# A change to a kernel

A Trainium2 kernel in raw Bass. Each change is traced through the code before it is run; then its result is given, and at the end why.

## The inputs

From the reference program:

~~~python
D_MODEL = 1024
BATCH = 1
SEQ = 512
DEPTH = 1
DEC_BATCH = 1
DEC_SEQ = 32
PAST_LEN = 128
CHUNK = 64
SSM_WIDTH = D_MODEL // 2
SSM_GROUP = 16
SSM_GROUPS = SSM_WIDTH // SSM_GROUP
SSM_STATE = 64
DT_MIN = 1e-3
DT_MAX = 1e-1
POOL_WIDTH = D_MODEL // 2
POOL_WINDOWS = (2, 4, 8, 16)
POOL_GROUPS = len(POOL_WINDOWS)
POOL_GROUP_IN = POOL_WIDTH // POOL_GROUPS
POOL_GROUP_OUT = D_MODEL // POOL_GROUPS
POOL_HIST = max(POOL_WINDOWS) - 1
N_BRANCHES = 2
IN_WIDTH = SSM_WIDTH + POOL_WIDTH + N_BRANCHES * D_MODEL
N_EXPERT_GROUPS = 4
EXPERTS_PER_GROUP = 8
N_EXPERTS = N_EXPERT_GROUPS * EXPERTS_PER_GROUP
TOP_K_INNER = 2
D_EXPERT = D_MODEL // 2
EPS = 1e-6
kernel_name = 'hybrid_s5_pool_hmoe_stream_step'
~~~

The reference program's inputs, by name, type and shape:

~~~text
x_prompt: float32 [1, 512, 1024]
x_sample: float32 [1, 32, 1024]
state_ssm_re: float32 [1, 1, 32, 64]
state_ssm_im: float32 [1, 1, 32, 64]
cache_pool: float32 [1, 1, 15, 512]
g_mix: float32 [1, 1024]
w_in: float32 [1, 1024, 3072]
ssm_a_re: float32 [1, 32, 64]
ssm_a_im: float32 [1, 32, 64]
ssm_log_dt: float32 [1, 32]
ssm_b_re: float32 [1, 32, 64, 16]
ssm_b_im: float32 [1, 32, 64, 16]
ssm_c_re: float32 [1, 32, 16, 64]
ssm_c_im: float32 [1, 32, 16, 64]
ssm_d: float32 [1, 32, 16]
w_glu_a: float32 [1, 512, 1024]
w_glu_b: float32 [1, 512, 1024]
pool_w: float32 [1, 4, 128, 256]
pool_scale: float32 [1, 1024]
w_out: float32 [1, 1024, 1024]
g_ffn: float32 [1, 1024]
w_router_group: float32 [1, 1024, 4]
w_router_expert: float32 [1, 1024, 4, 8]
w_exp_gate: float32 [1, 32, 1024, 512]
w_exp_up: float32 [1, 32, 1024, 512]
w_exp_down: float32 [1, 32, 512, 1024]
g_final: float32 [1024]
~~~

## The kernel

This version passes the check below. Parts that the changes do not touch are left out, as marked.

~~~python
from contextlib import ExitStack
import concourse.bass as bass
from concourse import mybir
ALU = mybir.AluOpType
ACT = mybir.ActivationFunctionType
F32 = mybir.dt.float32
I32 = mybir.dt.int32
X = mybir.AxisListType.X
P = 128
D = 1024
SEQ, DEC = 512, 32
NT = SEQ + DEC
# ... lines 13 to 19 stand in the diff
L = 8
NC = NT // L
PC = SEQ // L
G, N, Q = 32, 64, 16
NJ = G // 2
HIST = 15
WINDOWS = (2, 4, 8, 16)
NE, EG, EI = 32, 4, 8
F = 512
TILE = 64
EXTRA = (NT + TILE - 1) // TILE - 1
EPS = 1e-6
BIG = 3.0e38
NOV = NE * EXTRA * TILE
SKIP = 16384
HALF = NT // 2
SLOT = 4096
UPW = HIST + SEQ + HIST + DEC
# ... lines 38 to 42 left out
O_F = O_D + 8 * NT
O_XNT = O_F + SLOT
O_SGS = O_XNT + KD * NT
O_XTOK = O_SGS + 8 * NT
O_GB = O_XTOK + TT * D
O_MISC = O_GB + D
O_USQ = O_MISC + 1728
O_V = O_USQ + G * NC
O_UT = O_V + 4 * NT
O_Z = O_UT + 4 * UPW
O_GC = O_Z + 4 * NT
# ... lines 54 to 57 left out
O_JUNK0 = O_D + 2 * D
O_PROD = O_D + 2 * D
# ... lines 60 to 65 left out
O_COS, O_SIN = O_XTOK + 4 * D, O_XTOK + 5 * D
# ... lines 67 to 69 left out
O_WIN = O_D + 5 * NT
O_HISTROWS = O_USQ + D
O_X2T = O_GC
O_XG, O_XGT, O_GU, O_YSB = O_XTOK + SLOT, O_GB, O_GC, O_GC + D
O_H = (O_XNT + SLOT, O_SGS + SLOT)
RING = (0, SLOT, O_D, O_F, O_SGS, O_USQ, O_UT, 2 * SLOT, O_CPOW, O_XNT, O_XTOK)
# ... lines 76 to 78 left out
NP = NE // 2
M_ID, M_PAR, M_HIST, M_PW, M_A4, M_TMP, M_SS, M_FIN, M_TRI, M_INV, M_MASK, M_EB = (
# ... lines 81 to 94 left out
def encoder_step(nc, a, out):
    ctx = ExitStack()
    with ctx:
        arena = ctx.enter_context(nc.sbuf_tensor("arena", [P, END], F32))
        ps = ctx.enter_context(nc.psum_tensor("ps", [P, 8, 512], F32))
        x2_rows = nc.dram_tensor("x2_rows", (NT, D), F32).ap()
        y_parts = nc.dram_tensor("y_parts", (4 * NT, F), F32).ap()
        ov_rows = nc.dram_tensor("ov_rows", (NOV, 4), F32).ap()
        kd = nc.dram_tensor("k_taps", (P, 512), F32).ap()
        def sem(name):
            return ctx.enter_context(nc.semaphore(name))
        def at(offset, words, rows=P, row0=0):
            return arena[row0:row0 + rows, offset:offset + words]
        def misc(offset, words, rows=P, row0=0):
            return at(O_MISC + offset, words, rows, row0)
# ... lines 110 to 117 left out
        a4 = misc(M_A4, 64).rearrange("p (j o i) -> p j o i", j=NJ, o=2)
        ss, rstd = misc(M_SS, TT), misc(M_SS + 8, TT)
        ss2 = misc(M_SS + 25, TT)
        fin_cols = misc(M_FIN, 64)
        inv = misc(M_INV, 60).rearrange("p (g c) -> p g c", g=4)
        diag16 = misc(M_MASK, 16)
        ones = misc(M_ONES, P)
        x_tok = at(O_XTOK, TT * D).rearrange("p (i d) -> p i d", i=TT)
        g_b = at(O_GB, D)
        xn_t = at(O_XNT, KD * NT).rearrange("p (k t) -> p k t", k=KD)
        sgs = at(O_SGS, 8 * NT).rearrange("p (m t) -> p m t", m=8)
        sgp = at(O_SGP, 8 * NT).rearrange("p (m t) -> p m t", m=8)
        m_t = at(O_MT, 8 * NT).rearrange("p (m t) -> p m t", m=8)
        u_t = at(O_UT, 4 * NT).rearrange("p (m t) -> p m t", m=4)
        up_t = at(O_UPT, 4 * UPW).rearrange("p (g c) -> p g c", g=4)
        z_t = at(O_Z, 4 * NT).rearrange("p (g t) -> p g t", g=4)
# ... lines 134 to 136 left out
        vs = misc(M_TMP + 96, NJ * 2 * SC).rearrange("p (j r c) -> p j r c", j=NJ, r=2)
# ... lines 138 to 146 left out
        g_t = at(O_GT, 4 * NT).rearrange("p (b t) -> p b t", b=4)
        pool_w = at(O_POOLW, D)
# ... lines 149 to 158 left out
        zeros = at(O_Z, D)
        xn_row = [at(O_XROW, D), at(O_XROW + D, D)]
        junk0 = at(O_JUNK0, D)
        scan_tmp = misc(M_TMP, 64).rearrange("p (j o i) -> p j o i", j=NJ, o=2)
        scan_red = misc(M_TMP + 64, 32).rearrange("p (j o) -> p j o", j=NJ)
        sig_b = [at(O_TEMP + n * NT, NT) for n in range(2)]
        t1 = [at(O_TEMP + (2 + n) * NT, NT) for n in range(2)]
        t2 = [at(O_TEMP + (4 + n) * NT, NT) for n in range(2)]
# ... lines 167 to 170 left out
        x2_t = [at(O_X2T + n * D, D).rearrange("p (k t) -> p k t", k=KD) for n in range(2)]
        junk1 = at(O_GB, D)
        ring = [at(o, SLOT) for o in RING]
        xg = at(O_XG, D)
        xg_t = at(O_XGT, D).rearrange("p (k t) -> p k t", k=KD)
        gu_rows = [at(O_GU + n * F, F) for n in range(2)]
        h = [at(o, 4 * TILE).rearrange("p (k t) -> p k t", k=4) for o in O_H]
        y_sb = [at(O_YSB + n * F, F) for n in range(2)]
        x2_end = [ring[9][:, i * D:(i + 1) * D] for i in range(4)] + [ring[8][:, 0:D]]
# ... lines 180 to 185 stand in the diff
            words = 1
            for n in shape:
                words *= n
            free = [x for x in places if x[1] - x[0] >= words][0]
            ap = at(free[0], words)
            free[0] += words
            if len(shape) == 2:
                return ap.rearrange("p (a b) -> p a b", a=shape[0])
            if len(shape) == 3:
                return ap.rearrange("p (a b c) -> p a b c", a=shape[0], b=shape[1])
            if len(shape) == 4:
                return ap.rearrange("p (a b c d) -> p a b c d", a=shape[0], b=shape[1], c=shape[2])
            return ap
        slot_hot = [small(2, P) for _ in range(2)]
        onehot = small(TT, 2, NE)
        g_x = at(O_CPOW + SLOT, KD)
        places[1][0] += KD
        slot_id = [small(2, NE) for _ in range(2)]
        slot_val = [small(2, 2 * NE) for _ in range(2)]
        slot_no, prefer, ebase = small(2, TILE), small(NE), small(NE)
        row_no = small(TT, 2)
        half_less_1, skip_row = small(1), small(1)
        lgt, gh, lem, hot = small(36), small(EG), small(EG, EI), small(NE)
        g_max, g_best, m_1, m_2, best = (small(1) for _ in range(5))
        neg_g, neg_1, exps, e_sum, e_2 = small(1), small(1), small(EG), small(1), small(1)
        chosen, before = [small(NE) for _ in range(2)], small(NE)
        rank_mul, rank = small(2, NE), small(TT, 2)
        weight = small(TT, 2)
        unused, ids = small(NE), small(NE)
        y_row, x_row = small(NE).bitcast(I32), small(NP).bitcast(I32)
        slot_w = small(2, NE)
        counts = small(NE)
# ... lines 218 to 223 stand in the diff
        table = at(O_WR, NE * EXTRA + 8)[0:1].bitcast(I32)
        x_in = [sem(f"x_in{i}") for i in range(TT)]
        x_again, hist_out = sem("x_again"), sem("hist_out")
        small_in, b_loaded, c_loaded = sem("small_in"), sem("b_loaded"), sem("c_loaded")
        dt_ready = sem("dt_ready")
        g_in, w_stream, pw_in, wr_in = sem("g_in"), [sem(f"w_stream{n}") for n in range(4)], sem("pool_w_in"), sem("router_w_in")
        consts, zero_ready, rows_zeroed = sem("consts"), sem("zero_ready"), sem("rows_zeroed")
        route_consts, wr_ready = sem("route_consts"), sem("router_w_scaled")
# ... lines 232 to 236 left out
        step_dve, step_pool, ss_ready = sem("step_dve"), sem("step_pool"), sem("ss_ready")
# ... lines 238 to 257 left out
        gu_done, gu_copied, gu_turned = sem("gate_up_done"), sem("gate_up_copied"), sem("gate_up_turned")
        silu_ready, h_ready, down_done, y_ready = sem("silu_ready"), sem("h_ready"), sem("down_done"), sem("y_ready")
        y_stored = [sem("y_stored0"), sem("y_stored1")]
        ov_x, ov_w, ov_y = sem("overflow_x_in"), sem("overflow_w_in"), sem("overflow_y_stored")
        ov_put, ov_in, ov_idx = sem("overflow_put"), sem("overflow_table_in"), sem("overflow_rows_ready")
# ... lines 263 to 269 stand in the diff
        def w_slot(s, k):
            return slot(s).rearrange("p (k n) -> p k n", k=k)
        def expert_w(e, kind):
            l = 3 * e + kind
            return ring[l % NS].rearrange("p (k n) -> p k n", k=4 if kind == 2 else KD), w_arr[l % NS], 16 * (l // NS + 1)
        def overflow(eng, body, first=None):
# ... lines 276 to 278 left out
            with eng.If(any_extra > 0):
                if first is not None:
                    first()
# ... lines 282 to 288 left out
        def _(sp):
            def x_rows_in(i):
                return a["x_prompt"][0, i * P:(i + 1) * P] if i < 4 else a["x_sample"][0]
            for i in range(TT):
                sp.dma_start(x_tok[:ROWS[i], i, :], x_rows_in(i)).then_inc(x_in[i], 16)
# ... lines 294 to 298 left out
            def stream_in(b):
                src, k, _ = stream[b]
                sp.dma_start(w_slot(b % 3, k), src).then_inc(w_stream[b % 3], 16)
# ... lines 302 to 313 left out
            for r, name in enumerate(("ssm_c_re", "ssm_c_im")):
# ... lines 315 to 320 left out
            for r, name in enumerate(("ssm_b_re", "ssm_b_im")):
# ... lines 322 to 330 left out
            for n, name in enumerate(("re_p", "im_p", "re_s", "im_s")):
# ... lines 332 to 336 left out
            for i in range(TT):
                sp.dma_start(x_tok[:ROWS[i], i, :], x_rows_in(i)).then_inc(x_again, 16)
            sp.dma_start(at(O_CPOW, SLOT).rearrange("p (k n) -> p k n", k=8), w_out[1]).then_inc(w_stream[3], 16)
            sp.wait_ge(emptied["act"], emptied_by("act", NUM["hist"]))
            for n, name in enumerate(("hist_p", "hist_s")):
# ... lines 342 to 346 left out
            def load(l):
                sp.dma_start(ring[l % NS], experts[l % 3][l // 3]).then_inc(w_arr[l % NS], 16)
# ... lines 349 to 361 left out
            def freed(l):
# ... lines 363 to 365 left out
                else:
                    sp.wait_ge(gu_done, e + 1)
# ... lines 368 to 370 left out
            for n, e in enumerate(range(NE - IN_PIECES, NE)):
# ... lines 372 to 374 left out
                for q in range(4):
                    part = slice(q * QUARTER, (q + 1) * QUARTER)
                    for l in (gate, up):
                        sp.dma_start(ring[l % NS][:, part], experts[l % 3][e][:, part]).then_inc(gate_up_in[n][q], 16)
                freed(down)
                for q in range(2):
                    part = slice(2 * q * QUARTER, 2 * (q + 1) * QUARTER)
                    sp.dma_start(ring[down % NS][:, part], experts[2][e][:, part]).then_inc(down_in[n][q], 16)
            sp.wait_ge(x2_stored, 16 * TT)
            sp.wait_ge(down_done, NE - 3)
            sp.dma_start(ring[9].rearrange("p (i d) -> p i d", i=4),
                         x2_rows[0:SEQ].rearrange("(i p) d -> p i d", p=P)).then_inc(x2_back, 16)
            sp.dma_start(x2_end[4][0:DEC], x2_rows[SEQ:NT]).then_inc(x2_back, 16)
            sp.dma_start(g_end, a["g_final"].rearrange("(o d) -> o d", o=1).to_broadcast((P, D))).then_inc(g_in, 16)
            sp.wait_ge(counts_ready, 1)
            def more(i, n):
                sp.wait_ge(ov_done, n)
                for kind in range(3):
                    src = experts[kind][bass.ds(i // EXTRA, 1)].rearrange("o p n -> (o p) n")
# ... lines 394 to 402 stand in the diff
                sp.wait_ge(final_ready, n + 1)
                dst = out["y_prompt"][0, i * P:(i + 1) * P] if i < 4 else out["y_sample"][0]
                sp.dma_start(dst, x2_end[i][:ROWS[i]]).then_inc(outs_done, 16)
# ... lines 406 to 408 left out
        def _(pool):
            done = [0]
            def step(ins):
                done[0] += 1
                ins.then_inc(step_pool, 1)
                pool.wait_ge(step_pool, done[0])
            step(pool.memset(ident, 0.0))
            pool.affine_select(out=ident, in_=ident, compare_op=ALU.not_equal, fill=1.0, base=0,
                               pattern=[[-1, P]], channel_multiplier=1).then_inc(consts, 1)
            step(pool.memset(diag16, 0.0))
            for g in range(8):
                step(pool.affine_select(out=diag16, in_=diag16, compare_op=ALU.not_equal, fill=1.0, base=-16 * g,
                                        pattern=[[-1, 16]], channel_multiplier=1))
            step(pool.memset(tri, 1.0))
            pool.memset(ones, 1.0)
            step(pool.affine_select(out=tri, in_=tri, compare_op=ALU.is_gt, fill=0.0, base=0,
                                    pattern=[[1, P]], channel_multiplier=-1))
            for gi, w in enumerate(WINDOWS):
                for c in range(HIST):
                    last = pool.memset(inv[:, gi, c:c + 1], 1.0 / min(w, c + 1))
            last.then_inc(consts, 1)
            pool.memset(zeros, 0.0).then_inc(zero_ready, 1)
# ... lines 431 to 436 stand in the diff
            psum_waits(pool, "v3")
            pool.memset(toep, 0.0).then_inc(toep_zero, 1)
            pool.wait_ge(toep_zero, 2)
# ... lines 440 to 442 left out
                for b in range(4):
                    pool.dma_start(dst[:, b, :, 16 * s:P], taps[:, b, :, 0:P - 16 * s]).then_inc(toep_in, 16)
            psum_waits(pool, "uc3")
# ... lines 446 to 451 stand in the diff
                pool.wait_ge(halo_ready, 2)
                src, span, n = up_t[:, gi, :], 1, 0
                while span < w:
                    dst = win[n % 2]
                    step(pool.tensor_tensor(dst[:, 2 * span - 1:UPW], src[:, 2 * span - 1:UPW],
                                            src[:, span - 1:UPW - span], ALU.add))
                    src, span, n = dst, 2 * span, n + 1
# ... lines 459 to 461 left out
                step(pool.tensor_scalar(z[:, SEQ:NT], src[:, 2 * HIST + SEQ:UPW], 1.0 / w, None, ALU.mult))
                step(pool.tensor_tensor(z[:, 0:SEQ], z[:, 0:SEQ], up_t[:, gi, HIST:HIST + SEQ], ALU.subtract))
                pool.tensor_tensor(z[:, SEQ:NT], z[:, SEQ:NT], up_t[:, gi, 2 * HIST + SEQ:UPW],
# ... lines 465 to 473 left out
            pool.iota(slot_no, pattern=[[0, 2], [1, TILE]], base=0, channel_multiplier=0,
                      allow_small_or_imprecise_dtypes=True)
            pool.iota(prefer, pattern=[[-1, NE]], base=NE, channel_multiplier=0, allow_small_or_imprecise_dtypes=True)
            pool.iota(ebase, pattern=[[EXTRA * TILE, NE]], base=0, channel_multiplier=0,
                      allow_small_or_imprecise_dtypes=True)
            pool.iota(row_no, pattern=[[4 * P, TT], [2, 2]], base=1, channel_multiplier=4,
# ... lines 480 to 485 stand in the diff
                pool.dma_start(x2_rows[i * P:i * P + ROWS[i]], x_tok[:ROWS[i], i, :]).then_inc(x2_stored, 16)
            def gather(j):
                pool.indirect_dma_start(
                    out=xg, out_offset=None, in_=x2_rows,
                    in_offset=bass.IndirectOffsetOnAxis(ap=x_row[:, j:j + 1], axis=0),
                    bounds_check=NT - 1, oob_is_err=False).then_inc(xg_in[j % 2], 16)
# ... lines 492 to 495 left out
            gather(1)
            for e in range(NE):
                j = e // 2 + 2
# ... lines 499 to 511 stand in the diff
                    for k in range(2):
                        pool.indirect_dma_start(
                            out=ov_rows, out_offset=bass.IndirectOffsetOnAxis(ap=ov_row[:ROWS[i], i, k:k + 1], axis=0),
                            in_=ov_entry[:ROWS[i], i, k, :], in_offset=None,
                            bounds_check=NOV - 1, oob_is_err=False).then_inc(ov_put, 16)
                pool.wait_ge(ov_put, 16 * 2 * TT)
            def more(i, n):
                for half in range(2):
                    pool.dma_start(ov_tab[half * TILE:(half + 1) * TILE], ov_rows[bass.ds(i * TILE, TILE), :]).then_inc(ov_in, 16)
                pool.wait_ge(ov_idx, n)
                pool.sem_inc(ov_seen, 1)
                pool.indirect_dma_start(
                    out=xg[0:TILE], out_offset=None, in_=x2_rows,
                    in_offset=bass.IndirectOffsetOnAxis(ap=ov_x_row[0:TILE], axis=0),
                    bounds_check=NT - 1, oob_is_err=False).then_inc(ov_x, 16)
                pool.wait_ge(y_ready, n + NE)
                pool.sem_inc(ov_seen, 1)
                pool.indirect_dma_start(
                    out=y_parts, out_offset=bass.IndirectOffsetOnAxis(ap=ov_y_row, axis=0),
                    in_=y_sb[0], in_offset=None, bounds_check=4 * NT - 1, oob_is_err=False).then_inc(ov_y, 16)
                pool.wait_ge(ov_y, n * 16)
                pool.sem_inc(ov_done, 1)
# ... lines 534 to 539 stand in the diff
                act.dma_start(dst, src).then_inc(s, 16)
            def emptying(ins):
                ins.then_inc(emptied["act"], 1)
            act.wait_ge(ss_ready, 1)
            act.activation(misc(M_SS + 24, 1), rstd[:, 0:1], ACT.Sqrt)
            load(g_b, a["g_mix"][0:1].to_broadcast((P, D)), g_in)
            def square(i):
# ... lines 547 to 549 left out
                act.activation(junk0[:ROWS[i]], x_tok[:ROWS[i], i, :], ACT.Square,
                               accum_out=ss[:ROWS[i], i:i + 1]).then_inc(squares, 1)
            def root_in(group):
                i, n = GROUPS[group]
                act.wait_ge(mean_sq, group + 1)
                act.activation(rstd[:, i:i + n], ss[:, i:i + n], ACT.Sqrt).then_inc(root, 1)
            def turned_in(i):
                psum_waits(act, f"xt{i}")
                r = ROWS[i]
# ... lines 559 to 621 left out
            def square(n, half):
                i = OUT_ORDER[n]
                act.wait_ge(x2_ready, 2 * n + half + 1)
                if n or half:
                    act.wait_ge(squares2, 2 * n + half)
                act.activation(junk1[:ROWS[i], half * F:(half + 1) * F], x_tok[:ROWS[i], i, half * F:(half + 1) * F],
                               ACT.Square, accum_out=(ss, ss2)[half][:ROWS[i], i:i + 1]).then_inc(squares2, 1)
            def turned_out(n, half):
                r = ROWS[OUT_ORDER[n]]
                act.wait_ge(x2_turned, 2 * n + half + 1)
                if n >= 2:
                    act.wait_ge(lg_done, n - 1)
                src = ps[:, 4 + half, :].rearrange("p (k t) -> p k t", k=4)
                act.activation(x2_t[n % 2][:, 4 * half:4 * half + 4, 0:r], src[:, :, 0:r], ACT.Copy).then_inc(x2t_ready, 1)
            def root_out(n):
                i = OUT_ORDER[n]
                act.wait_ge(mean2, n + 1)
                act.activation(rstd[:ROWS[i], i:i + 1], ss[:ROWS[i], i:i + 1], ACT.Sqrt).then_inc(root2, 1)
            def exps_out(n):
                i = OUT_ORDER[n]
                r = ROWS[i]
# ... lines 643 to 645 left out
                act.activation(exps[:r], lgt[:r, 0:EG], ACT.Exp, bias=neg_g[:r], accum_out=e_sum[:r]).then_inc(exp_ready, 1)
                act.activation(e_2[:r], m_2[:r], ACT.Exp, bias=neg_1[:r]).then_inc(exp_ready, 1)
                act.activation(misc(M_SS + 24, 1), misc(M_ID, 1), ACT.Sqrt if n + 1 < TT else ACT.Silu)
# ... lines 649 to 660 left out
            def gate_up_out(par, done, scale):
                act.wait_ge(gu_done, done)
                act.activation(gu_rows[par], ps[:, 2 + par, :], ACT.Copy, scale=scale).then_inc(gu_copied, 1)
            def gate(par, turned):
                act.wait_ge(gu_turned, turned)
                src = ps[:, 4 + par, :].rearrange("p (k t) -> p k t", k=4)
                act.activation(h[par], src[:, :, 0:TILE], ACT.Silu).then_inc(silu_ready, 1)
# ... lines 668 to 678 left out
                gate_up_out(0, n + NE, ov_tab[:, 2:3])
                gate(0, n + NE)
            overflow(act, more)
# ... lines 682 to 698 stand in the diff
            def step(ins):
                done[0] += 1
                ins.then_inc(step_dve, 1)
                dve.wait_ge(step_dve, done[0])
            def tt(out_, x0, x1, op):
                step(dve.tensor_tensor(out_, x0, x1, op))
            def ts(out_, x0, s0, op0, s1=None, op1=None):
                if op1 is None:
                    step(dve.tensor_scalar(out_, x0, s0, None, op0))
                else:
                    step(dve.tensor_scalar(out_, x0, s0, s1, op0, op1))
            def stt(out_, x0, s0, x1, op0, op1):
                step(dve.scalar_tensor_tensor(out=out_, in0=x0, scalar=s0, in1=x1, op0=op0, op1=op1))
            def inverse_root(mean, r):
                tmp = misc(M_SS + 16, TT)[0:r.shape[0], 0:r.shape[1]]
                step(dve.reciprocal(r, r))
                tt(tmp, r, r, ALU.mult)
                tt(tmp, tmp, mean, ALU.mult)
                ts(tmp, tmp, -0.5, ALU.mult, 1.5, ALU.add)
                tt(r, r, tmp, ALU.mult)
# ... lines 719 to 724 left out
            step(dve.memset(ss, 1.0))
            dve.memset(rstd, 1.0).then_inc(ss_ready, 1)
            def mean_in(group):
                i, n = GROUPS[group]
                mean = ss[:, i:i + n]
                dve.wait_ge(squares, i + n)
                dve.tensor_scalar(mean, mean, 1.0 / D, EPS, ALU.mult, ALU.add).then_inc(mean_sq, 1)
            def root_taken(group):
# ... lines 733 to 735 left out
                inverse_root(ss[:, i:i + n], rstd[:, i:i + n])
            def scaled(i):
                r = ROWS[i]
                if i >= 2:
                    psum_waits(dve, f"xt{i - 2}")
                dve.scalar_tensor_tensor(out=xn_row[i % 2][:r], in0=x_tok[:r, i, :], scalar=rstd[:r, i:i + 1],
# ... lines 742 to 758 left out
            psum_waits(dve, "par")
            pp = pair(NUM["par"])
# ... lines 761 to 822 left out
            for k in (1, 2, 4):
                shape = (P, k, NJ)
                tmp = misc(M_TMP + 320, k * NJ).rearrange("p (t j) -> p t j", t=k)
# ... lines 826 to 862 left out
            tmp = prod[:, 0:256].rearrange("p (j q) -> p j q", j=NJ)
# ... lines 864 to 873 left out
            tmp = prod.rearrange("p (j t q) -> p j t q", j=NJ, t=9)
# ... lines 875 to 884 left out
            tmp = prod[:, 0:256].rearrange("p (j q) -> p j q", j=NJ)
# ... lines 886 to 927 left out
            def turn_back(r):
# ... lines 929 to 937 left out
                sample = vs[:, 4 * r:4 * r + 4].rearrange("p (b n) r c -> p b (n r) c", b=2)
# ... lines 939 to 1022 left out
            def residual(n, half):
                i = OUT_ORDER[n]
                r = ROWS[i]
                dve.wait_ge(out_done, 2 * n + half + 1)
                if r == P:
                    x_i = x_tok[:, i, half * F:(half + 1) * F]
                    dve.tensor_tensor(x_i, ps[:, 2 * (n % 2) + half, :], x_i, ALU.add).then_inc(x2_ready, 1)
                else:
                    for g in (2 * half, 2 * half + 1):
                        x_i = x_tok[:r, i, g * 256:(g + 1) * 256]
                        last = dve.tensor_tensor(x_i, ps[g * r:(g + 1) * r, 0, 0:256], x_i, ALU.add)
                    last.then_inc(x2_ready, 1)
            def norm(n):
                i = OUT_ORDER[n]
                r = ROWS[i]
                mean, root_i = ss[:r, i:i + 1], rstd[:r, i:i + 1]
                dve.wait_ge(squares2, 2 * n + 2)
                tt(mean, mean, ss2[:r, i:i + 1], ALU.add)
                dve.tensor_scalar(mean, mean, 1.0 / D, EPS, ALU.mult, ALU.add).then_inc(mean2, 1)
# ... lines 1042 to 1098 left out
            def take_ids(n):
                dve.wait_ge(id_done, n + 1)
                tt(ids, ids, ps[:, 7, 0:NE], ALU.add)
            def take_values(n):
                w_all = slot_w.rearrange("p a e -> p (a e)")
                dve.wait_ge(val_done, n + 1)
                dve.tensor_tensor(w_all, w_all, ps[:, 6, P:P + 2 * NE], ALU.add).then_inc(val_taken, 1)
# ... lines 1106 to 1122 left out
            ts(unused, ids, 0.0, ALU.is_equal, skip_row, ALU.mult)
            stt(y_row, ids, half_less_1, unused, ALU.add, ALU.add)
            by_pair = y_row.rearrange("p (j two) -> p j two", two=2)
            for half in range(2):
                part = slice(64 * half, 64 * half + 64)
                last = dve.tensor_scalar(x_row[part], by_pair[part, :, half], 2, None, ALU.logical_shift_right)
# ... lines 1129 to 1133 left out
            def x_out(turned, t=P):
                dve.wait_ge(xt_done, turned)
                src = ps[:, 0:2, :].rearrange("p h (k t) -> p (h k) t", k=4)
# ... lines 1137 to 1139 left out
            for n in range(2):
                dve.wait_ge(xt_done, n + 1)
                dve.tensor_tensor(xg_t[:, :, n * TILE:(n + 1) * TILE], ps[:, n, :].rearrange("p (k t) -> p k t", k=KD),
                                  g_x.unsqueeze(2).to_broadcast((P, KD, TILE)), ALU.mult).then_inc(xt_ready, 1)
            dve.wait_ge(count_done, 1)
            step(dve.tensor_copy(counts, ps[:, 7, 256:256 + NE]))
            for j in range(EXTRA):
                ts(used_f[:, :, j], counts[0:1], float(TILE * (j + 1)), ALU.is_gt)
            step(dve.tensor_copy(table[:, 0:NE * EXTRA].rearrange("p (e j) -> p e j", e=NE), used_f))
            step(dve.tensor_reduce(best[0:1], counts[0:1], X, ALU.max))
            ts(best[0:1], best[0:1], float(TILE), ALU.is_gt)
# ... lines 1151 to 1154 left out
            stt(ov_f, rank, -float(TILE), ov_f, ALU.add, ALU.add)
            over = ov_entry[:, :, :, 3]
            ts(over, rank, float(TILE), ALU.is_lt, 1048576.0, ALU.mult)
            tt(ov_f, ov_f, over, ALU.add)
            step(dve.tensor_copy(ov_row, ov_f))
# ... lines 1160 to 1165 stand in the diff
                dve.tensor_tensor(h[par], src[:, :, TILE:2 * TILE], h[par], ALU.mult).then_inc(h_ready, 1)
            def result(par, done, scale):
                dve.wait_ge(down_done, done)
                dve.tensor_scalar(y_sb[par], ps[:, 6 + par, :], scale, None, ALU.mult).then_inc(y_ready, 1)
            for e in range(NE):
# ... lines 1171 to 1176 stand in the diff
            def more(i, n):
                dve.wait_ge(ov_in, n * 32)
                dve.tensor_scalar(ov_unused, ov_tab[:, 0:1], 0.0, skip_row, ALU.is_equal, ALU.mult).then_inc(ov_skip, 1)
                dve.wait_ge(ov_skip, n)
                dve.scalar_tensor_tensor(out=ov_y_row, in0=ov_tab[:, 0:1], scalar=half_less_1, in1=ov_unused,
                                         op0=ALU.add, op1=ALU.add).then_inc(ov_y_idx, 1)
                dve.wait_ge(ov_y_idx, n)
                dve.tensor_scalar(ov_x_row, ov_y_row, 2, None, ALU.logical_shift_right).then_inc(ov_idx, 1)
                x_out(n + NP + 1, TILE)
# ... lines 1186 to 1210 stand in the diff
                i = NUM[name]
                if i >= 4:
                    owner = TASKS[i - 4][1]
                    pe.wait_ge(emptied[owner], emptied_by(owner, i - 4))
                return pair(i)
            def end(ins):
                ins.then_inc(psum_ready, 1)
            pe.wait_ge(consts, 1)
            def turn_tile(i):
                dst, r = begin(f"xt{i}"), ROWS[i]
# ... lines 1221 to 1224 left out
                end(last)
# ... lines 1226 to 1230 left out
            def arrived(b):
                pe.wait_ge(w_stream[b % 3], 16 * (b // 3 + 1))
# ... lines 1233 to 1242 left out
            dst = begin("par")
# ... lines 1244 to 1247 left out
            end(last)
            pe.wait_ge(emptied["act"], emptied_by("act", NUM["xt4"]))
            def project(name, w, rhs, m, kk):
# ... lines 1251 to 1255 left out
                end(last)
            end(half_project(u_0, w, 0, 1))
# ... lines 1258 to 1263 left out
            end(last)
# ... lines 1265 to 1319 left out
            def y_block(r):
                dst = begin(f"y{r}")
                for n in range(4):
# ... lines 1323 to 1326 left out
                    for ri in range(2):
                        for g in range(2):
                            rows = slice(64 * g, 64 * g + 64)
# ... lines 1330 to 1378 left out
            pe.wait_ge(w_stream[3], 16)
            w1 = at(O_CPOW, SLOT).rearrange("p (k n) -> p k n", k=8)
            def out_part(n, part):
                i, half = OUT_ORDER[n], part // 4
# ... lines 1383 to 1387 left out
            def turn_x2(n, half):
                i = OUT_ORDER[n]
                r = ROWS[i]
                pe.wait_ge(x2_ready, 2 * n + half + 1)
# ... lines 1392 to 1397 left out
            def logits(n, half):
                r = ROWS[OUT_ORDER[n]]
                pe.wait_ge(x2t_ready, 2 * n + half + 1)
# ... lines 1401 to 1492 left out
            def gate_up(par, x_t, w_gate, w_up, pieces=None):
# ... lines 1494 to 1499 left out
                last.then_inc(gu_done, 1)
# ... lines 1501 to 1505 left out
            def down(par, w_down, pieces=None):
                for k in range(4):
                    if pieces is not None and k % 2 == 0:
                        pe.wait_ge(down_in[pieces][k // 2], 16)
                    for half in range(2):
                        last = pe.matmul(ps[half * TILE:(half + 1) * TILE, 6 + par, :], h[par][:, k, :],
                                         w_down[:, k, half * F:(half + 1) * F], start=(k == 0), stop=(k == 3))
# ... lines 1513 to 1525 left out
            pe.matmul(ps[:, 7, 256:256 + NE], ones, before, start=True, stop=True).then_inc(count_done, 1)
            def first_products(e):
# ... lines 1528 to 1530 left out
                gate_up(e % 2, xg_t[:, :, e % 2 * TILE:(e % 2 + 1) * TILE], weights(e, 0), weights(e, 1), piece_of(e))
# ... lines 1532 to 1535 left out
            def down_product(e):
                pe.wait_ge(h_ready, e)
                if e >= 3:
                    pe.wait_ge(y_ready, e - 2)
# ... lines 1540 to 1556 left out
            pe.wait_ge(y_ready, NE)
            pe.wait_ge(counts_ready, 1)
            def more(i, n):
                pe.wait_ge(ov_x, n * 16)
                turn_x(TILE)
                pe.wait_ge(xt_ready, n + NP + 1)
                pe.wait_ge(ov_w, n * 48)
                gate_up(0, xg_t[:, :, 0:TILE], ring[0].rearrange("p (k n) -> p k n", k=KD),
                        ring[1].rearrange("p (k n) -> p k n", k=KD))
                pe.wait_ge(gu_copied, n + NE)
                turn_gate_up(0)
# ... lines 1568 to 1586 stand in the diff
        "w_exp_down", "g_final"]
_OUTS = [("y_prompt", (1, SEQ, D)), ("y_sample", (1, DEC, D)), ("re_p", (1, 1, G, N)), ("im_p", (1, 1, G, N)),
         ("hist_p", (1, 1, HIST, 512)), ("re_s", (1, 1, G, N)), ("im_s", (1, 1, G, N)), ("hist_s", (1, 1, HIST, 512))]
def kernel(**inputs):
# ... lines 1591 to 1605 left out
~~~

## The check

Each version is built for the chip and then run in the instruction-level simulator with its race detector on. The run must end, and the outputs must be finite and agree with the reference within bounds. A version can fail by a data race, a semaphore race, a deadlock, NaN or inf, wrong values, a read of memory that it has not written, or a refusal by the build. The simulator fills memory that was never written with NaN and refuses most reads of bytes that still belong to an earlier tile.

## Change 1, to the kernel above

~~~diff
--- before.py
+++ after.py
@@ -13,7 +13,8 @@
 TT = 5
 ROWS = [128, 128, 128, 128, 32]
 OUT_ORDER = (4, 0, 1, 2, 3)
-END_ORDER = (4, 0, 1, 2, 3)
+LOAD_ORDER = (4, 0, 1, 2, 3)
+END_ORDER = (0, 4, 1, 2, 3)
 IN_PIECES = 3
 GROUPS = ((0, 1), (1, 2), (3, 2))
 KD = D // P
@@ -180,6 +181,7 @@
         y_end = [ring[(10, 0)[i // 2]][:, i % 2 * 2 * D:(i % 2 + 1) * 2 * D] for i in range(4)] + [ring[8][:, D:3 * D]]
         g_end = ring[8][:, 3 * D:4 * D]
         junk2 = ring[1][:, 0:D]
+        token_no, picks = ring[3][:, 0:NT], ring[3][:, NT:2 * NT]
         places = [[O_MISC + M_PAR, O_MISC + M_SS], [O_CPOW + SLOT, O_D], [O_UT + SLOT, O_GC],
                   [O_USQ + SLOT, O_UT], [O_D + SLOT, O_F]]
         def small(*shape):
@@ -218,6 +220,7 @@
         ov_f, ov_entry = small(TT, 2), small(TT, 2, 4)
         ov_row = small(TT, 2).bitcast(I32)
         ov_tab, ov_unused = small(4), small(1)
+        last_i, last_token, eps_col = small(1).bitcast(I32), small(1), small(1)
         ov_y_row, ov_x_row = small(1).bitcast(I32), small(1).bitcast(I32)
         used_f = at(O_MISC + M_PAR, NE * EXTRA)[0:1].rearrange("p (e j) -> p e j", e=NE)
         ov_mul = at(O_MISC + M_PAR, TT * 2 * NE).rearrange("p (i k e) -> p i k e", i=TT, k=2)
@@ -263,7 +266,10 @@
         ov_skip, ov_y_idx = sem("overflow_skip"), sem("overflow_y_row")
         ov_done, ov_seen, y_all = sem("overflow_done"), sem("overflow_seen"), sem("y_all")
         x2_back, y_back = sem("x2_back"), [sem(f"y_back{i}") for i in range(TT)]
-        sample_sum, sum_done, squares3, mean3, root3, final_ready = sem("sample_sum"), sem("sum_done"), sem("squares3"), sem("mean3"), sem("root3"), sem("final_ready")
+        parts_zeroed, token_no_ready, picks_ready = sem("y_parts_zeroed"), sem("token_no_ready"), sem("picks_ready")
+        sample_rows, sample_picked, sample_sum = sem("sample_rows_added"), sem("sample_picked"), sem("sample_sum")
+        rows_added, pair_sum = sem("rows_added"), sem("pair_sum")
+        sum_done, squares3, root3, final_ready = sem("sum_done"), sem("squares3"), sem("root3"), sem("final_ready")
         def psum_waits(eng, name):
             eng.wait_ge(psum_ready, NUM[name] + 1)
         experts = [a[f"w_exp_{n}"][0].rearrange("e (p k) n -> e p (k n)", p=P) for n in ("gate", "up", "down")]
@@ -394,9 +400,9 @@
                     sp.dma_start(ring[kind], src).then_inc(ov_w, 16)
             overflow(sp, more)
             sp.wait_ge(y_all, 1)
-            for par in range(2):
-                sp.wait_ge(y_stored[par], 16 * NP)
-            for i in END_ORDER:
+            sp.wait_ge(y_stored[0], 16 * NP)
+            sp.wait_ge(y_stored[1], 16 * (NP - 1))
+            for i in LOAD_ORDER:
                 src = y_parts[4 * i * P:4 * (i * P + ROWS[i])].rearrange("(t k) n -> t (k n)", k=4)
                 sp.dma_start(y_end[i][:ROWS[i]], src).then_inc(y_back[i], 16)
             for n, i in enumerate(END_ORDER):
@@ -431,6 +437,12 @@
             pool.memset(bbd, 0.0).then_inc(toep_zero, 1)
             pool.wait_ge(zero_ready, 1)
             pool.dma_start(ov_rows.rearrange("(p n) c -> p (n c)", p=P), zeros[:, 0:NOV * 4 // P]).then_inc(rows_zeroed, 16)
+            pool.wait_ge(w_stream[0], 16)
+            by_part = y_parts.rearrange("(p n) c -> p (n c)", p=P)
+            span = 4 * NT * F // P
+            for c in range(0, span, D):
+                w = min(D, span - c)
+                pool.dma_start(by_part[:, c:c + w], zeros[:, 0:w]).then_inc(parts_zeroed, 16)
             pool.wait_ge(taps_ready, 4)
             pool.dma_start(kd, k_sb).then_inc(taps_out, 16)
             pool.wait_ge(taps_out, 16)
@@ -446,6 +458,7 @@
             pool.memset(up_t[:, :, 0:HIST], 0.0).then_inc(halo_ready, 1)
             pool.tensor_copy(up_t[:, :, HIST + SEQ:2 * HIST + SEQ], hist_t).then_inc(halo_ready, 1)
             pool.wait_ge(rows_zeroed, 16)
+            pool.wait_ge(parts_zeroed, 16 * (-(-4 * NT * F // P // D)))
             pool.wait_ge(h_ready_y, 2)
             for gi, w in enumerate(WINDOWS):
                 pool.wait_ge(emptied["act"], emptied_by("act", NUM[f"up{gi}"]))
@@ -480,6 +493,7 @@
                       allow_small_or_imprecise_dtypes=True)
             pool.iota(skip_row, pattern=[[0, 1]], base=SKIP, channel_multiplier=4, allow_small_or_imprecise_dtypes=True)
             step(pool.memset(half_less_1, -1.0))
+            step(pool.memset(eps_col, EPS))
             pool.memset(half_less_1[64:P], 0.0).then_inc(route_consts, 1)
             for n, i in enumerate(OUT_ORDER):
                 pool.wait_ge(x2_ready, 2 * n + 2)
@@ -499,13 +513,20 @@
                 if e % 2 == 0 and j < NP:
                     pool.wait_ge(xt_done, j + 1)
                     gather(j)
+                if e == NE - 1:
+                    break
+                if e == NE - 2:
+                    pool.wait_ge(gu_done, NE - 1)
+                    pool.iota(token_no, pattern=[[1, NT]], base=0, channel_multiplier=0,
+                              allow_small_or_imprecise_dtypes=True).then_inc(token_no_ready, 1)
                 pool.wait_ge(y_ready, e + 1)
                 pool.indirect_dma_start(
                     out=y_parts, out_offset=bass.IndirectOffsetOnAxis(ap=y_row[:, e:e + 1], axis=0),
                     in_=y_sb[e % 2], in_offset=None, bounds_check=4 * NT - 1, oob_is_err=False).then_inc(y_stored[e % 2], 16)
             def put_entries():
-                for par in range(2):
-                    pool.wait_ge(y_stored[par], 16 * NP)
+                pool.wait_ge(y_stored[0], 16 * NP)
+                pool.wait_ge(y_stored[1], 16 * (NP - 1))
+                pool.wait_ge(y_ready, NE)
                 pool.sem_inc(ov_done, 1)
                 pool.wait_ge(ov_ready, 1)
                 for i in range(TT):
@@ -534,6 +555,15 @@
             pool.wait_ge(counts_ready, 1)
             overflow(pool, more, put_entries)
             pool.sem_inc(y_all, 1)
+            pool.wait_ge(x2_back, 32)
+            pool.wait_ge(y_back[4], 16)
+            for k in range(2):
+                x_i = x2_end[4][:DEC]
+                pool.tensor_tensor(x_i, x_i, y_end[4][:DEC, k * D:(k + 1) * D], ALU.add).then_inc(sample_rows, 1)
+                pool.wait_ge(sample_rows, k + 1)
+            for i in (2, 3):
+                pool.wait_ge(y_back[i], 16)
+                pool.tensor_tensor(x2_end[i], x2_end[i], y_end[i][:, 0:D], ALU.add).then_inc(rows_added, 1)
         @block.scalar
         def _(act):
             def load(dst, src, s):
@@ -682,17 +712,18 @@
             act.activation(misc(M_SS + 24, 1), misc(M_ID, 1), ACT.Sqrt)
             for n, i in enumerate(END_ORDER):
                 r = ROWS[i]
+                if i == 4:
+                    act.wait_ge(sample_sum, 1)
+                    src = x2_end[i][:r].rearrange("p (h n) -> p h n", h=2)
+                else:
+                    act.wait_ge(sum_done, i + 1)
+                    src = ps[:r, 2 * i:2 * i + 2, :]
                 if n:
-                    act.wait_ge(sum_done, n)
-                    act.wait_ge(squares3, n)
-                    src = ps[:r, 2 * i:2 * i + 2, :]
-                else:
-                    act.wait_ge(sample_sum, 2)
-                    src = x2_end[i][:r].rearrange("p (h n) -> p h n", h=2)
+                    act.wait_ge(root3, n)
                 act.activation(junk2[:r].rearrange("p (h n) -> p h n", h=2), src,
-                               ACT.Square, accum_out=ss[:r, i:i + 1]).then_inc(squares3, 1)
-                act.wait_ge(mean3, n + 1)
-                act.activation(rstd[:r, i:i + 1], ss[:r, i:i + 1], ACT.Sqrt).then_inc(root3, 1)
+                               ACT.Square, scale=1.0 / 32, accum_out=ss[:r, i:i + 1]).then_inc(squares3, 1)
+                act.wait_ge(squares3, n + 1)
+                act.activation(rstd[:r, i:i + 1], ss[:r, i:i + 1], ACT.Sqrt, bias=eps_col[:r]).then_inc(root3, 1)
         @block.vector
         def _(dve):
             done = [0]
@@ -1160,6 +1191,8 @@
             step(dve.tensor_copy(ov_entry[:, :, :, 0], row_no))
             step(dve.tensor_copy(ov_entry[:, :, :, 1], weight))
             dve.tensor_copy(ov_entry[:, :, :, 2], rstd.unsqueeze(2).to_broadcast((P, TT, 2))).then_inc(ov_ready, 1)
+            ts(last_i, y_row[:, NE - 1:NE], 2, ALU.logical_shift_right)
+            step(dve.tensor_copy(last_token, last_i))
             def hidden(par, ready):
                 dve.wait_ge(silu_ready, ready)
                 src = ps[:, 4 + par, :].rearrange("p (k t) -> p k t", k=4)
@@ -1171,6 +1204,9 @@
                 hidden(e % 2, e + 1)
                 if e % 2 == 0 and e + 2 < NE:
                     x_out(e // 2 + 3)
+                if e == NE - 1:
+                    dve.wait_ge(token_no_ready, 1)
+                    dve.tensor_scalar(picks, token_no, last_token, None, ALU.is_equal).then_inc(picks_ready, 1)
                 if e >= 2:
                     dve.wait_ge(y_stored[e % 2], 16 * (e // 2))
                 result(e % 2, e + 1, slot_w[:, 0, e:e + 1])
@@ -1186,25 +1222,35 @@
                 hidden(0, n + NE)
                 result(0, n + NE, ov_tab[:, 1:2])
             overflow(dve, more)
+            dve.wait_ge(x2_back, 32)
+            def add_pair(i):
+                dve.wait_ge(y_back[i], 16)
+                dve.tensor_tensor(y_end[i][:, 0:D], y_end[i][:, 0:D], y_end[i][:, D:2 * D], ALU.add).then_inc(pair_sum, 1)
+            def final(n):
+                i = END_ORDER[n]
+                r = ROWS[i]
+                dve.wait_ge(root3, n + 1)
+                mean, root_i, tmp = ss[:r, i:i + 1], rstd[:r, i:i + 1], misc(M_SS + 16, 1, r)
+                step(dve.reciprocal(root_i, root_i))
+                tt(tmp, root_i, root_i, ALU.mult)
+                stt(tmp, mean, EPS, tmp, ALU.add, ALU.mult)
+                ts(tmp, tmp, -0.5, ALU.mult, 1.5, ALU.add)
+                tt(root_i, root_i, tmp, ALU.mult)
+                x_i, g_i = (x.rearrange("p (h n) -> p h n", h=2) for x in (x2_end[i][:r], g_end[:r]))
+                dve.scalar_tensor_tensor(out=x_i, in0=x_i if i == 4 else ps[:r, 2 * i:2 * i + 2, :], scalar=root_i,
+                                         in1=g_i, op0=ALU.mult, op1=ALU.mult).then_inc(final_ready, 1)
+            add_pair(0)
+            add_pair(1)
+            dve.wait_ge(sample_rows, 2)
+            dve.wait_ge(sample_picked, 1)
+            sample = x2_end[4][:DEC].rearrange("p (h n) -> p h n", h=2)
+            dve.tensor_tensor(sample, ps[:DEC, 6:8, :], sample, ALU.add).then_inc(sample_sum, 1)
             dve.wait_ge(g_in, 32)
-            dve.wait_ge(x2_back, 32)
-            last = END_ORDER[0]
-            dve.wait_ge(y_back[last], 16)
-            for k in range(2):
-                x_i = x2_end[last][:ROWS[last]]
-                dve.tensor_tensor(x_i, x_i, y_end[last][:ROWS[last], k * D:(k + 1) * D], ALU.add).then_inc(sample_sum, 1)
-                dve.wait_ge(sample_sum, k + 1)
-            for n, i in enumerate(END_ORDER):
-                r = ROWS[i]
-                dve.wait_ge(squares3, n + 1)
-                mean, root_i = ss[:r, i:i + 1], rstd[:r, i:i + 1]
-                dve.tensor_scalar(mean, mean, 1.0 / D, EPS, ALU.mult, ALU.add).then_inc(mean3, 1)
-                dve.wait_ge(mean3, n + 1)
-                dve.wait_ge(root3, n + 1)
-                inverse_root(mean, root_i)
-                x_i, g_i = (x.rearrange("p (h n) -> p h n", h=2) for x in (x2_end[i][:r], g_end[:r]))
-                dve.scalar_tensor_tensor(out=x_i, in0=ps[:r, 2 * i:2 * i + 2, :] if n else x_i, scalar=root_i,
-                                         in1=g_i, op0=ALU.mult, op1=ALU.mult).then_inc(final_ready, 1)
+            final(0)
+            dve.wait_ge(rows_added, 1)
+            dve.tensor_tensor(x2_end[2], x2_end[2], y_end[2][:, D:2 * D], ALU.add).then_inc(pair_sum, 1)
+            for n in range(1, TT):
+                final(n)
         @block.tensor
         def _(pe):
             def begin(name):
@@ -1568,19 +1614,35 @@
                 pe.wait_ge(h_ready, n + NE)
                 down(0, ring[2].rearrange("p (k n) -> p k n", k=4))
             overflow(pe, more)
-            pe.wait_ge(x2_back, 32)
+            pe.wait_ge(y_all, 1)
             def add(i, part, first, end):
                 for half in range(2):
                     last = pe.matmul(ps[:, 2 * i + half, :], ident, part[:, half * F:(half + 1) * F], start=first, stop=end)
                 return last
-            for i in END_ORDER[1:]:
-                if i == 3:
-                    pe.wait_ge(y_all, 1)
+            def pick(i, bank, first, end):
+                r = ROWS[i]
+                for half in range(2):
+                    rows = slice(half * TILE, (half + 1) * TILE)
+                    last = pe.matmul(ps[:r, bank + half, :], picks[rows, i * P:i * P + r], y_sb[1][rows, :], start=first, stop=end)
+                return last
+            pe.wait_ge(picks_ready, 1)
+            pick(4, 6, True, True).then_inc(sample_picked, 1)
+            pe.wait_ge(x2_back, 32)
+            for i in range(2):
                 add(i, x2_end[i], True, False)
-            for i in END_ORDER[1:]:
-                pe.wait_ge(y_back[i], 16)
-                add(i, y_end[i][:, 0:D], False, False)
-                add(i, y_end[i][:, D:2 * D], False, True).then_inc(sum_done, 1)
+                pick(i, 2 * i, False, False)
+            for i in range(2):
+                pe.wait_ge(pair_sum, i + 1)
+                add(i, y_end[i][:, 0:D], False, True).then_inc(sum_done, 1)
+            pick(2, 4, True, False)
+            pe.wait_ge(sample_sum, 1)
+            pick(3, 6, True, False)
+            pe.wait_ge(pair_sum, 3)
+            add(2, x2_end[2], False, True).then_inc(sum_done, 1)
+            pe.wait_ge(y_back[3], 16)
+            add(3, y_end[3][:, D:2 * D], False, False)
+            pe.wait_ge(rows_added, 2)
+            add(3, x2_end[3], False, True).then_inc(sum_done, 1)
 _INS = ["x_prompt", "x_sample", "state_ssm_re", "state_ssm_im", "cache_pool", "g_mix", "w_in", "ssm_a_re",
         "ssm_a_im", "ssm_log_dt", "ssm_b_re", "ssm_b_im", "ssm_c_re", "ssm_c_im", "ssm_d", "w_glu_a", "w_glu_b",
         "pool_w", "pool_scale", "w_out", "g_ffn", "w_router_group", "w_router_expert", "w_exp_gate", "w_exp_up",
~~~

### Trace

1. Hunks in order.
- `END_ORDER` becomes (0,4,1,2,3); `LOAD_ORDER` keeps the old order for the `y_end` loads.
- `token_no`, `picks`: words 0:544 and 544:1088 of `ring[3]`.
- Smalls `last_i`, `last_token`, `eps_col`: one word each.
- New semaphores; `mean3` goes.
- SP: waits 256 on `y_stored[0]` and 240 on `y_stored[1]`.
- Pool: zeroes `y_parts`, waits on that, memsets `eps_col`, breaks at e=31, writes the `token_no` iota at e=30, changes the `put_entries` waits, and adds tail rows into `x2_end[4]`, `[2]`, `[3]`.
- ACT: mean by `scale=1/32`, root with `bias=eps_col`.
- DVE: `last_token`, `picks`, a new tail.
- PE: `pick` matmuls replace the last expert's scatter; banks 0 to 7 at the tail.

2. Zeroing. `y_parts` has 2176 rows of 512, so `by_part` is 128 x 8704. Columns go in steps of 1024: eight full DMAs and one of 512, nine in all, giving 144. The wait is `16 * (-(-4 * NT * F // P // D))`: -8704 // 1024 = -9, so 144. Each source slice lies within the 1024 words memset in `zeros`. Pool's own z writes come after the wait. The scatters are later on the same instruction stream, after the full count, as the Trainium skill's DMA page requires of dependent DMAs. Any unprinted alias of words 512:1024 of O_Z cannot be checked.

3. Does `pool.wait_ge(w_stream[0], 16)` admit a different increment? Block b=3 reuses slot 0, so it should follow use of b=0; the count is then already 16. The exact SP lines between are left out. The printed position of `stream_in` is early, and pool has already issued the constants.

4. Scatter counts. Pool scatters e=0..30: sixteen even (256) and fifteen odd (240). Both new waits match. DVE at e=31 waits `y_stored[1]` for 16*15 = 240, available from e=29. At e=30 it waits for 240 on `y_stored[0]`, from e=28. No wait needs the removed scatter.

5. Is `ring[3]` free for the iota? With 11 slots, l%11=3 last occurs at l=91: e=30, kind 1, the up weights. Pool waits `gu_done` for 31, which counts e=0..30. Loads 92..95 use slots 4..7, and overflow loads use 0..2. The quartered load was consumed by that same PE product. `places[4]` ends at O_F, where this slot begins, so no small lies inside it.

6. Cycle at e=30/31? Pool's last gather is at e=26, so PE's product for e=30 needs nothing that pool issues after its new wait. DVE finishes result(30), then at e=31 waits `token_no_ready`; pool needs only `y_ready` 30 and `gu_done` 31 to get there. `picks` precedes result(31). No cycle appears.

7. Values of `picks`. `y_row` is 4t+2k+half, so a shift by 2 yields t; both 64-row halves hold the same slots. For an unused slot, 16384+4p-1 shifts to at least 4095, outside 0..543, so its row is zero. Could zero times NaN arise, since those rows were formerly skipped by the bounds check? `y_sb[1]` is fully written by result(31). Unused `xg` rows keep older contents, and the storage at O_XTOK+4D equals O_COS, written earlier. The passing kernel already carries such rows through transpose and products. With zero `slot_w` those y rows are finite zeros.

8. `pick` shapes: lhsT is `picks[rows, i*P:i*P+r]`, 64 x r; rhs is 64 x 512 on the same partitions; output is r x 512, one bank. For i=4 the columns are 512..543. Half 0 goes to the even bank and half 1 to the odd. Do two row tiles write one bank concurrently? In every `pick` call row tile 0 and row tile 64 use different banks, and repeats at 6 and 7 keep the same assignment. The neighbouring `add` uses all rows.

9. PSUM owners. PE waits `y_ready` 32 before overflow and `y_all` after it; every overflow pass has pool waiting `y_ready` n+32. So banks 6 and 7 have been read. `xt_ready`, `gu_copied` and `h_ready` cover banks 0 to 5. `pick(4, 6, True, True)` is read by DVE after `sample_picked`; PE waits `sample_sum` before `pick(3, 6, True, False)` overwrites it.

10. `y_sb[1]` could be overwritten by overflow, but result there uses par 0 only. `y_ready` 32 orders result(31) before PE's read.

11. Tail sums. i=0,1: x2 + pick + (y0+y1) from `add_pair`. i=2: pick, then x2_end after pool added y0 and DVE y1, `pair_sum` 3. i=3: pick, y1, then x2+y0 after `rows_added` 2. i=4: x2+y0+y1 on pool, plus the PSUM pick on DVE. Each first matmul has start=True over the whole bank and none after it does.

12. Tail order. DVE: pairs 0 and 1, sample sum, final(0), `rows_added`, `pair_sum` 3, finals. ACT: `sum_done` 1, `sample_sum`, `sum_done` 2, 3, 4. PE increments `sum_done` for 0, 1, 2, 3 in order, matching `i + 1`. final(0) needs only `sum_done` 1, which PE gives before waiting `sample_sum`, itself already issued by DVE. Pool needs only loads. The chain ends. ACT reads a bank pair only after PE finished it; DVE reads it after ACT's `root3`.

13. Normalisation. Square(x/32) sums to x²/1024, the mean; Sqrt adds `eps_col`. DVE forms (mean+EPS)*root_i² once, then the same refinement step. `eps_col` is written before `route_consts` and reaches ACT through `token_no_ready`, `picks_ready` and the sums. ACT waits its own `squares3` before the root and `root3` before reusing `junk2`. PSUM operands on DVE number one per instruction, and pool touches only SBUF.

14. Whether three more words fit `places`, and what shares their bytes, rests on left-out constants. `ov_mul` overlays the first 320 words at M_PAR, where the early `slot_hot` requests go; these smalls are requested late.

15. The riskiest access is the reuse of `ring[3]` for `picks`, closed by `pool.wait_ge(gu_done, NE - 1)` and `token_no_ready`. No fault follows from the printed lines; the remaining doubt is hidden aliases of O_Z and the small areas. The forecast is that the check passes.

Verdict before the run: it passes the check (chance of passing: 82 in 100).

### Result

The version passed the check. It also gave the right result on a Trainium2 chip.

## Why change 1 passed

A near version failed with a data race:

~~~text
RaceCondition: Serialization hazard (Pool instruction with Q7 core 4 writing SBUF partitions 64-79 then Pool instruction with Q7 core 0 writing SBUF partitions 64-79): the earlier instruction is Pool instruction #180 and engine Pool is only synchronized with Pool instructions through #179 when the current instruction issues; two Q7 cores both reading, or both writing, the same 16 SBUF partitions at the same time can corrupt data and hang the Pool engine (seen on trn2 hardware). Make the Pool engine wait for the earlier instruction's completion before it issues the current one.
Earlier instruction:
[cut]
~~~

From that version to this one:

~~~diff
--- before.py
+++ after.py
@@ -494,5 +494,5 @@
             pool.iota(skip_row, pattern=[[0, 1]], base=SKIP, channel_multiplier=4, allow_small_or_imprecise_dtypes=True)
             step(pool.memset(half_less_1, -1.0))
-            pool.memset(eps_col, EPS)
+            step(pool.memset(eps_col, EPS))
             pool.memset(half_less_1[64:P], 0.0).then_inc(route_consts, 1)
             for n, i in enumerate(OUT_ORDER):
~~~

The fragile place is the new `eps_col` memset, placed directly before `pool.memset(half_less_1[64:P], 0.0).then_inc(route_consts, 1)`. The two write different words, so this is no overlap of data. But Pool's Q7 cores are counted from the operand's start partition. For `eps_col`, starting at 0, partitions 64-79 belong to core 4; for `half_less_1[64:P]`, starting at 64, they belong to core 0.

The rule comes from the message: two Q7 cores both writing the same 16 partitions at the same time can corrupt data and hang Pool, so Pool must wait for the earlier instruction's completion. The Trainium skill's GPSIMD page adds that consecutive Pool instructions are no barrier between cores.

`step(pool.memset(eps_col, EPS))` supplies that wait: `step` increments `step_pool` and waits on it. In the near version the memset was bare, and Pool was synchronized only through #179. The message cuts off the instruction names, but #180 is likely the `eps_col` memset and #179 the stepped `half_less_1` memset, since the wrapper is the only difference.

Before the change, `step(pool.memset(half_less_1, -1.0))` stood directly before the shifted memset and protected it. An unstepped instruction inserted between them is not covered by that earlier wait.

The trace in hindsight. The pass was forecast without testing the pair that the near version breaks. Step 13 says `eps_col` "is written before `route_consts`" and follows its value to ACT, but never compares the start partitions of the two neighbouring memsets or credits `step`. Step 15 names `ring[3]` as the riskiest access instead.

Step 12 is false in "final(0) needs only `sum_done` 1": `final(0)` waits for `root3` 1, and DVE reaches it only after `sample_rows` 2, `sample_picked` 1 and `g_in` 32. The chain still ends.

Steps 2, 3 and 14 leave doubts on left-out lines; step 5 assumes `NS` is 11, also unprinted. The simulator pass raised no fault there on this run; the chip result is a separate right output.

To carry over. When a Pool instruction is inserted before another whose operand starts at a different partition, check that Pool waits for the inserted one's completion, even if the two touch different words, because different Q7 cores may serve the same 16 partitions.
